# A change to a kernel

A Trainium2 kernel in raw Bass. Each change is traced through the code before it is run; then its result is given, and at the end why.

## The inputs

From the reference program:

~~~python
D_MODEL = 1024
BATCH = 1
SEQ = 512
DEPTH = 2
DEC_BATCH = 8
DEC_SEQ = 16
PAST_LEN = 1024
CHUNK = 64
HEAD_DIM = 64
H_RET = 6
H_SWA = 6
KV_SWA = 2
G_SWA = H_SWA // KV_SWA
H_CA = 4
MIX_WIDTH = (H_RET + H_SWA + H_CA) * HEAD_DIM
SWA_WINDOW = 128
SWA_PREV_CHUNKS = SWA_WINDOW // CHUNK
SWA_ROWS = SWA_PREV_CHUNKS * CHUNK
CA_PREV_CHUNKS = 8
CA_ROWS = CA_PREV_CHUNKS * CHUNK
REL_CLIP = 128
N_REL = 2 * REL_CLIP + 1
D_FF = 2816
CONV_W = 3
EPS = 1e-6
ROPE_BASE = 10000.0
NEG_INF = -1e30
SPLIT_HEADS = (H_RET, H_RET, H_RET, H_RET, H_SWA, KV_SWA, KV_SWA, H_CA, H_CA, H_CA)
SPLIT_SIZES = tuple(h * HEAD_DIM for h in SPLIT_HEADS)
IN_COLS = sum(SPLIT_SIZES)
kernel_name = "hybrid_streaming_encoder_step"
_drawn_inputs = setup_inputs
def setup_inputs(seed: int = 0) -> dict:
    key = jax.random.key(seed)
    ks = jax.random.split(key, 24)
    f32 = jnp.float32
    def nrm(k, shape, scale):
        return jax.random.normal(k, shape, f32) * scale
    swa_rows = min(SWA_ROWS, PAST_LEN)
    ca_rows = min(CA_ROWS, PAST_LEN)
    return {
        "x_prompt": nrm(ks[0], (BATCH, SEQ, D_MODEL), 1.0),
        "x_sample": nrm(ks[1], (DEC_BATCH, DEC_SEQ, D_MODEL), 1.0),
        "cache_swa_k": nrm(ks[2], (DEPTH, DEC_BATCH, swa_rows, KV_SWA, HEAD_DIM), 1.0),
        "cache_swa_v": nrm(ks[3], (DEPTH, DEC_BATCH, swa_rows, KV_SWA, HEAD_DIM), 1.0),
        "cache_ca_k": nrm(ks[4], (DEPTH, DEC_BATCH, ca_rows, H_CA, HEAD_DIM), 1.0),
        "cache_ca_v": nrm(ks[5], (DEPTH, DEC_BATCH, ca_rows, H_CA, HEAD_DIM), 1.0),
        "state_ret": nrm(ks[6], (DEPTH, DEC_BATCH, H_RET, HEAD_DIM, HEAD_DIM), 1.0),
        "state_ffn_conv": nrm(ks[7], (DEPTH, DEC_BATCH, CONV_W - 1, D_FF), 1.0),
        "w_in": nrm(ks[8], (DEPTH, D_MODEL, IN_COLS), D_MODEL ** -0.5),
        "w_out": nrm(ks[9], (DEPTH, MIX_WIDTH, D_MODEL), MIX_WIDTH ** -0.5),
        "attn_sinks": nrm(ks[10], (DEPTH, H_SWA), 0.5),
        "rel_bias_table": nrm(ks[11], (DEPTH, N_REL, H_CA), 0.1),
        "norm_mix": 1.0 + nrm(ks[12], (DEPTH, D_MODEL), 0.01),
        "norm_ffn": 1.0 + nrm(ks[13], (DEPTH, D_MODEL), 0.01),
        "w_gate": nrm(ks[14], (DEPTH, D_MODEL, D_FF), D_MODEL ** -0.5),
        "w_up": nrm(ks[15], (DEPTH, D_MODEL, D_FF), D_MODEL ** -0.5),
        "conv_w": nrm(ks[16], (DEPTH, CONV_W, D_FF), CONV_W ** -0.5),
        "conv_b": nrm(ks[17], (DEPTH, D_FF), 0.01),
        "w_down": nrm(ks[18], (DEPTH, D_FF, D_MODEL), D_FF ** -0.5),
        "norm_final": 1.0 + nrm(ks[19], (D_MODEL,), 0.01),
    }
def setup_inputs(seed=0):
    import zlib
    import numpy as np
    out = dict(_drawn_inputs(seed))
    spreads = {}
    factors = {'attn_sinks': 64.0,
     'rel_bias_table': 4.815,
     'norm_mix': 3.362,
     'norm_ffn': 4.892,
     'conv_b': 7.32,
     'norm_final': 32.353}
    for name, (base, spread) in spreads.items():
        noise = np.random.default_rng([zlib.crc32(name.encode()), seed]).standard_normal(out[name].shape)
        drawn = base * np.exp(spread * noise) if base else spread * noise
        out[name] = jnp.asarray(drawn.astype(out[name].dtype))
    for name, factor in factors.items():
        out[name] = (out[name] * factor).astype(out[name].dtype)
    return out
~~~

## The kernel

This version passes the check below. Parts that the changes do not touch are left out, as marked.

~~~python
import concourse.bass as bass
from concourse import mybir
from contextlib import ExitStack
F32 = mybir.dt.float32
F32R = mybir.dt.float32r
ALU = mybir.AluOpType
ACT = mybir.ActivationFunctionType
AX = mybir.AxisListType
DEPTH, D_MODEL, D_FF, HEAD_DIM = 2, 1024, 2816, 64
SEQ, STREAMS, STEP = 512, 8, 16
P = 128
PROMPT_BLOCKS = SEQ // P
BLOCKS = PROMPT_BLOCKS + 1
SAMPLE = PROMPT_BLOCKS
FRAMES = SEQ + STREAMS * STEP
HALF = FRAMES // 2
HALF_PROMPT, HALF_SAMPLE = SEQ // 2, STREAMS * STEP // 2
KT = D_MODEL // P
GRAIN = 64
H_RET, H_SWA, KV_SWA, G_SWA, H_CA = 6, 6, 2, 3, 4
SWA_CACHE, CA_CACHE = 128, 512
# ... lines 22 to 33 left out
GROUPS, FEATURES, FEATURE_UNIT = 4, 8, 16
# ... lines 35 to 44 left out
FFN_HALVES = 2
# ... lines 46 to 67 left out
class Signal:
    def __init__(self, sem, keys):
        self.sem, self.keys = sem, list(keys)
        self.place = {k: n + 1 for n, k in enumerate(self.keys)}
        self.sent = 0
    def done(self, instruction, key):
# ... lines 74 to 79 stand in the diff
          swa_kt, swa_v, ca_kt, ca_v, ret_state, conv_state, y_out, feat_out, tokv_out, ret_p_out, ret_s_out, conv_out,
          swa_kt_copy, swa_v_copy, ca_kt_copy, ca_v_copy):
    ctx = ExitStack()
    with ctx:
        def sb(name, shape, dt=F32, scope=ctx):
            return scope.enter_context(nc.sbuf_tensor(name, shape, dt))
        def sem(name):
            return ctx.enter_context(nc.semaphore(name))
        def signal(name, keys):
            return Signal(sem(name), keys)
        X = sb("X", [P, KT, FRAMES])
# ... lines 91 to 94 left out
        GAIN = sb("GAIN", [P, DEPTH, 2, KT])
        GAINF = sb("GAINF", [P, KT])
# ... lines 97 to 102 left out
        MEAN = sb("MEAN", [P, H_RET])
        ROOT = sb("ROOT", [GRAIN, 2, HALF // GRAIN])
        RSC = sb("RSC", [P, BLOCKS])
# ... lines 106 to 116 left out
        with ExitStack() as under:
            SQ = sb("SQ", [P, FRAMES], scope=under)
            ACC = sb("ACC", [P, FRAMES], scope=under)
# ... lines 120 to 122 left out
        RS = sb("RS", [P, FRAMES])
        with ExitStack() as ffn:
# ... lines 125 to 129 left out
            YT = sb("YT", [P, FRAMES], scope=ffn)
# ... lines 131 to 135 left out
        F = sb("F", [P, 8, FRAMES])
# ... lines 137 to 143 left out
        MS = sb("MS", [P, 5, P])
# ... lines 145 to 152 left out
        PSUM = ctx.enter_context(nc.psum_tensor("PSUM", [P, 8, 512], F32))
        def const(name):
            return CONST[:, _C[name][0]:_C[name][1]]
        IDENT, ONES = const("ident"), const("ones")
        WINDOW = const("window")
        raw_loaded = [sem(f"raw_loaded{s}") for s in range(2)]
        hi_ready = [sem(f"hi_ready{s}") for s in range(2)]
        lo_ready = [sem(f"lo_ready{s}") for s in range(2)]
        unit_used = [sem(f"unit_used{s}") for s in range(2)]
        const_loaded, once_loaded, gain_loaded = sem("const_loaded"), sem("once_loaded"), sem("gain_loaded")
        SP_X, ACT_X = (2, 3, 5, 7), (1, 4, 6)
        x_loaded = [sem(f"x_loaded{k}") for k in range(KT)]
        sinks_loaded = sem("sinks_loaded")
        ONCE = 16 * 2
        states_loaded, rel_loaded, rel_rows_loaded = sem("states_loaded"), sem("rel_loaded"), sem("rel_rows_loaded")
        swa_loaded, swa_values_loaded = sem("swa_loaded"), sem("swa_values_loaded")
        cak_loaded = [sem(f"cak_loaded{s}") for s in range(2)]
        cav_loaded = [sem(f"cav_loaded{s}") for s in range(2)]
        hist_loaded = sem("hist_loaded")
        copied, attention_stored, tails_stored, y_stored = (sem("copied"), sem("attention_stored"),
                                                            sem("tails_stored"), sem("y_stored"))
        STORES = 4
        state_stored = sem("state_stored")
# ... lines 176 to 181 stand in the diff
        normed_lo = signal("normed_lo", [(n, k) for n in NORMS for k in range(KT)])
        residual = sem("residual")
        RESIDUALS = KT * (1 + FFN_HALVES)
        grouped = signal("grouped", [(g, b) for g in range(GROUPS) for b in range(SAMPLE)])
        token_ready = signal("token_ready", [(g, b) for g in range(GROUPS) for b in range(BLOCKS)])
        in_copied = signal("in_copied", range(FEATURES))
# ... lines 188 to 269 left out
        def bank(key, width=512):
            return PSUM[:, (order[key] + FIRST_BANK) % 8, 0:width]
        sinks_negated = sem("sinks_negated")
# ... lines 273 to 291 left out
        pool_passed, sync_passed = sem("pool_passed"), sem("sync_passed")
        pads_zeroed, hist_placed = sem("pads_zeroed"), sem("hist_placed")
        gate_copied = sem("gate_copied")
        tails_kept = sem("tails_kept")
        tap_done, gelu_done, up_copied = sem("tap_done"), sem("gelu_done"), sem("up_copied")
        conv_step = sem("conv_step")
        product_done = sem("product_done")
        y_hi, y_lo = sem("y_hi"), sem("y_lo")
# ... lines 300 to 306 stand in the diff
        def unit_use(l, n, extra=0):
            return l * SLOT_USES + n // 2 + extra
        def product_wait(engine, l, n, extra=0):
            engine.wait_ge(unit_used[n % 2], CREDIT + unit_use(l, n, extra) + 1)
        def group_bank(g, b):
            return (GROUP_BANK[g] + b) % 8
        def group_wait(engine, l, g, b):
            if b < SAMPLE:
# ... lines 315 to 351 left out
        CA_WIDTH = CA_CACHE + STEP
# ... lines 353 to 361 left out
        def _(sp):
            def load_unit(l, n, source, extra=0, width=KT * P):
                s = n % 2
                sp.wait_ge(lo_ready[s], CREDIT + unit_use(l, n, extra))
                sp.dma_start(RAW[:, s, 0:width], source).then_inc(raw_loaded[s], 16)
            load_unit(0, 0, w_in[0, 0])
            for k in SP_X:
                sp.dma_start(X[:, k, :], x_in[:, k, :]).then_inc(x_loaded[k], 16)
            load_unit(0, 1, w_in[0, 1])
            for k in range(KT):
                sp.wait_ge(x_loaded[k], 16)
                nc.sync.sem_inc(residual, 1)
# ... lines 374 to 380 stand in the diff
                    load_unit(l, n, w_in[l, n, :, 0:unit_width(n)], width=unit_width(n))
                    if n == 10:
                        column_sums.wait(sp, l, "mix")
                        for b2 in range(2):
                            sp.dma_start(CAK[:, b2, :, :], ca_kt[l, b2]).then_inc(cak_loaded[b2], 16)
                    if n == 11:
                        for b2 in range(2):
                            sp.dma_start(CAV[:, b2, :, :], ca_v[l, b2]).then_inc(cav_loaded[b2], 16)
                rotary_step.wait(sp, l, (SAMPLE, 4))
                sp.dma_start(STAB[:, :], rel_rows[l]).then_inc(rel_rows_loaded, 16)
                ret_done.wait(sp, l, ("out", SAMPLE))
                sp.dma_start(TAB[:, :, :], rel[l]).then_inc(rel_loaded, 16)
                def load_keys(r):
                    att_done.wait(sp, l, ("cas scores", r - 1, 1))
                    for b2 in range(2):
                        sp.dma_start(CAK[:, b2, :, :], ca_kt[l, 2 * r + b2]).then_inc(cak_loaded[b2], 16)
                def load_values(r):
                    att_done.wait(sp, l, ("cas out", r - 1))
                    for b2 in range(2):
                        sp.dma_start(CAV[:, b2, :, :], ca_v[l, 2 * r + b2]).then_inc(cav_loaded[b2], 16)
                load_keys(1)
                load_keys(2)
                product_wait(sp, l, IN_UNITS - 1)
                sp.dma_start(SWK[:, :, :], swa_kt[l]).then_inc(swa_loaded, 16)
                load_values(1)
                load_keys(3)
                sp.dma_start(SWV[:, :, :], swa_v[l]).then_inc(swa_values_loaded, 16)
# ... lines 408 to 411 left out
                sp.wait_ge(attention_stored, 16 * STORES * (l + 1))
                sp.sem_inc(sync_passed, 1)
                sp.wait_ge(residual, l * RESIDUALS + KT + 1)
                sp.dma_start(HIST[:, :, :, :], conv_state[l]).then_inc(hist_loaded, 16)
                with sp.Fori(0, FFN_HALVES) as h:
                    with sp.Fori(0, FF_HALF) as f:
                        for j in range(2):
                            load_unit(l, FFN_UNIT + j, w_gu[l, h, f, j], extra=h * FFN_EXTRA + f)
                    with sp.Fori(0, KT) as m:
                        for j in range(2):
                            load_unit(l, DOWN_UNIT + j, w_down[l, h, m, j, :, 0:DOWN_SPLIT[j] * P],
# ... lines 423 to 436 stand in the diff
                    squares_step.done(nc.gpsimd.tensor_tensor((SQ if k else ACC)[:, :], X[:, k, :], X[:, k, :],
                                                              ALU.mult), (name, max(2 * k - 1, 0)))
                    if k:
                        squares_step.wait(pool, l, (name, 2 * k - 1))
                        squares_step.done(nc.gpsimd.tensor_tensor(ACC[:, :], ACC[:, :], SQ[:, :], ALU.add),
                                          (name, 2 * k))
            def rotate(l, b):
# ... lines 444 to 449 left out
                d0 = _C["decay"][0] + 12 * int(b == SAMPLE)
# ... lines 451 to 453 left out
                rotary_step.done(nc.gpsimd.tensor_tensor(a[:, :, 0:half], x[:, :, half:], table("sin", 0, half),
                                                         ALU.mult), (b, 0))
                rotary_step.done(nc.gpsimd.tensor_tensor(a[:, :, half:], x[:, :, 0:half], table("sin", half, half),
                                                         ALU.mult), (b, 1))
                rotary_step.wait(pool, l, (b, 1))
                rotary_step.done(nc.gpsimd.tensor_tensor(x, x, table("cos", 0, HEAD_DIM), ALU.mult), (b, 2))
                rotary_step.wait(pool, l, (b, 2))
                rotary_step.done(nc.gpsimd.tensor_tensor(x, x, a, ALU.add), (b, 3))
                rotary_step.wait(pool, l, (b, 3))
# ... lines 463 to 470 stand in the diff
                    rotate(l, b)
                zeroed.done(nc.gpsimd.memset(SPREAD[:, 0:H_RET * P], 0.0), "retention")
                ret_done.wait(pool, l, ("out", SAMPLE))
# ... lines 474 to 481 left out
                token_ready.wait(pool, l, (2, SAMPLE))
# ... lines 483 to 496 left out
                in_copied.wait(pool, l, FEATURES - 1)
                token_ready.wait(pool, l, (VALUES, SAMPLE))
                pool.dma_start(feat_out[l], F[:, :, :]).then_inc(attention_stored, 16)
# ... lines 500 to 510 left out
                def ffn_tile(t):
# ... lines 512 to 521 left out
                    nc.gpsimd.tensor_tensor(prompt_of(YT[:, :]), prompt_of(UT[:, :]),
                                            halves(CT[:, 0:SEQ]), ALU.mult).then_inc(product_done, 1)
                    ct_streams = bass.AP(tensor=CT[:, :].tensor, offset=CT[:, CONV_ROW:].offset,
                                         ap=[CT[:, :].ap[0], [4 * CONV_STREAM, 2], [CONV_STREAM, 4], [1, STEP]])
                    nc.gpsimd.tensor_tensor(
                        sample_of(YT[:, :]).rearrange("p a (b t) -> p a b t", t=STEP),
                        sample_of(UT[:, :]).rearrange("p a (b t) -> p a b t", t=STEP),
                        ct_streams, ALU.mult).then_inc(product_done, 1)
# ... lines 530 to 534 left out
                for out, src in ((swa_kt_copy, swa_kt), (swa_v_copy, swa_v)):
                    pool.dma_start(out[l], src[l]).then_inc(copied, 16)
                with pool.Fori(2 * STREAMS, FF_TILES) as t:
                    ffn_tile(t)
# ... lines 539 to 545 stand in the diff
        @block.scalar
        def _(act):
            def hi(l, n, extra=0, width=KT * P):
                s = n % 2
# ... lines 550 to 552 left out
                nc.scalar.activation(WH[:, s, 0:width], RAW[:, s, 0:width], ACT.Copy).then_inc(hi_ready[s], 1)
            def norm(l, name):
                column_sums.wait(act, l, name)
                if name == "mix":
                    nc.scalar.activation(RSC[:, :], PSUM[:, 7, 0:BLOCKS], ACT.Sqrt, bias=const("eps"),
                                         scale=1.0 / D_MODEL)
# ... lines 559 to 561 left out
            def norm_hi(l, name, which, first_residual, tiles=range(KT)):
                for k in tiles:
                    xh = norm_tile(name, k)[0]
                    act.wait_ge(residual, first_residual + k + 1 - KT)
                    normed_hi.done(nc.scalar.activation(xh, X[:, k, :], ACT.Copy,
                                                        scale=GAIN[:, bass.ds(l, 1), which, k:k + 1]
                                                        .rearrange("p a b -> p (a b)")), (name, k))
            def take_qk(l, b):
                turned.wait(act, l, b)
                cols = slice(P * b, P * b + P)
# ... lines 572 to 579 left out
            def take_group(l, g):
                for b in range(BLOCKS):
                    group_wait(act, l, g, b)
                    parts = ((0, 1, ACT.Copy), (1, 4, ACT.Silu)) if g == 2 else ((0, GROUP_WIDTH[g] // P, ACT.Copy),)
                    for first, end, function in parts:
                        last = nc.scalar.activation(T[:, b, 4 * g + first:4 * g + end, :],
                                                    PSUM[:, group_bank(g, b), P * first:P * end]
                                                    .rearrange("p (s n) -> p s n", n=P),
                                                    function, scale=RSC[:, b:b + 1])
# ... lines 589 to 632 left out
            def take_turns(l, u):
                kind, i = u
                for m, k in enumerate(turn_jobs(u)):
                    att_done.wait(act, l, k)
                    if kind == "swa":
                        count, _ = swa_keys(i)
# ... lines 639 to 647 left out
                        src, dst = bank(k, w), TURNED[:, i % 2, 512 * m:512 * m + w]
                    out_act.done(nc.scalar.activation(dst, src, ACT.Copy), k)
            act.dma_start(X[:, 0, :], x_in[:, 0, :]).then_inc(x_loaded[0], 16)
# ... lines 651 to 656 stand in the diff
            norm_hi(0, "mix", 0, KT, [1])
            hi(0, 1)
# ... lines 659 to 664 stand in the diff
            act.dma_start(GAINF[:, :], gain_final).then_inc(once_loaded, 16)
            act.dma_start(CONVP[:, :, :, :], conv_par).then_inc(once_loaded, 16)
# ... lines 667 to 672 stand in the diff
                        rstd_ready.wait(act, l, "mix columns")
                    for g in range(GROUPS):
                        if n == GROUP_UNIT[g] + KT // SLABS:
# ... lines 676 to 700 left out
                for b, a in MIX_JOBS:
                    att_done.wait(act, l, ("mix", b, a))
# ... lines 703 to 716 left out
                for h in range(FFN_HALVES):
                    with act.Fori(0, FF_HALF) as f:
# ... lines 719 to 726 left out
                        nc.scalar.activation(CT[:, :], GP[:, 2:], ACT.Copy, scale=par(2)).then_inc(tap_done, 1)
# ... lines 728 to 733 left out
                        nc.scalar.activation(YH[:, f, :], YT[:, :], ACT.Copy).then_inc(y_hi, 1)
                    following = h == FFN_HALVES - 1 and l < DEPTH - 1
                    for m in range(KT - 1):
                        for j in range(2):
                            hi(l, DOWN_UNIT + 2 + j, h * FFN_EXTRA + m, DOWN_SPLIT[j] * P)
                        if following:
                            norm_hi(l + 1, "mix", 0, (l + 1) * RESIDUALS + KT, [m])
                    if h < FFN_HALVES - 1:
                        for j in range(2):
                            hi(l, FFN_UNIT + j, FFN_EXTRA)
                    if following:
# ... lines 745 to 750 stand in the diff
                else:
                    act.wait_ge(half_added, DEPTH * FFN_HALVES)
                cols = slice(HALF * a, HALF * (a + 1))
                nc.scalar.activation(UT[:, cols], X[:, KT - 1, cols], ACT.Square).then_inc(last_square, 1)
            for a in range(2):
# ... lines 756 to 761 stand in the diff
                s = n % 2
                dve.wait_ge(hi_ready[s], unit_use(l, n, extra) + 1)
                nc.vector.tensor_tensor(WL[:, s, 0:width], RAW[:, s, 0:width], WH[:, s, 0:width].bitcast(F32),
                                        ALU.subtract).then_inc(lo_ready[s], 1)
            def reciprocal_root(l, name):
                root_ready.wait(dve, l, name)
                rstd_ready.done(nc.vector.reciprocal(RS[:, :], RS[:, :]), name)
            def norm_lo(l, name, which, first_residual, tiles=range(KT)):
                for k in tiles:
                    xh, xl = norm_tile(name, k)
                    dve.wait_ge(residual, first_residual + k + 1 - KT)
                    normed_hi.wait(dve, l, (name, k))
                    normed_lo.done(nc.vector.scalar_tensor_tensor(out=xl, in0=X[:, k, :],
# ... lines 775 to 798 left out
            def prompt_state(l, i):
                key = ("state", i)
                ret_done.wait(dve, l, key)
                for h2 in range(2):
                    rows, cols = slice(64 * h2, 64 * h2 + 64), slice(64 * h2, 64 * h2 + 64)
# ... lines 804 to 840 left out
            def spread_keys(l, h):
                if h == 3:
                    ret_done.wait(dve, l, ("out", SAMPLE))
# ... lines 844 to 861 left out
            def retention_variance(l):
                var = VAR[:, :, :].rearrange("p b h -> p (b h)")
                ret_stat.wait(dve, l, (SAMPLE, 4))
# ... lines 865 to 869 left out
            def retention_step(l, f):
# ... lines 871 to 882 left out
                if f == 5:
# ... lines 884 to 887 left out
                    in_copied.wait(dve, l, 1)
# ... lines 889 to 914 left out
            def place_swa_queries(l):
                zeroed.wait(dve, l, "swa queries")
                for g in range(G_SWA):
                    for kv in range(KV_SWA):
                        rows = slice(64 * kv, 64 * kv + 64)
                        c = (kv * G_SWA + g) * STEP
                        last = nc.vector.tensor_copy(QS[rows, :, c:c + STEP],
                                                     F[rows, SWA_Q + g, SEQ:].rearrange("p (b t) -> p b t", t=STEP))
                queries_spread.done(last, "swa")
            def take_scores(l, u):
                kind, i = u
                if kind == "swa":
                    count, w0 = swa_keys(i)
                    scores = PS[:, :].rearrange("p (h n) -> p h n", h=H_SWA)[:, :, w0:]
                    for k in score_jobs(u):
                        att_done.wait(dve, l, k)
                        _, _, kv, g = k
# ... lines 932 to 971 left out
                else:
                    p = sample_probs(i)
                    for a, k in enumerate(score_jobs(u)):
                        att_done.wait(dve, l, k)
                        cols = slice(CA_CACHE, CA_WIDTH) if a else slice(0, CA_CACHE)
# ... lines 977 to 1044 left out
            for l in range(DEPTH):
                for n in range(2, IN_UNITS):
                    lo(l, n, width=unit_width(n))
                    if n == 4:
                        root_ready.wait(dve, l, "mix")
# ... lines 1050 to 1052 left out
                    if n == 8:
                        states_zeroed.done(nc.vector.memset(SP[:, :, :, :], 0.0), "states")
                        rstd_ready.wait(dve, l, "mix")
                        states_zeroed.wait(dve, l, "states")
                    if n == 9 and l == 0:
                        dve.wait_ge(sinks_loaded, 32)
                        nc.vector.tensor_scalar(NSINK[:, :, :], SINK[:, :, :], -1.0, None, ALU.mult)\
                            .then_inc(sinks_negated, 1)
                        nc.vector.tensor_scalar(NSINKR[0:SWA_ROWS, :], SINKR[0:SWA_ROWS, :], -1.0, None, ALU.mult)\
                            .then_inc(sinks_negated, 1)
                        dve.wait_ge(sinks_negated, 2)
                    if 0 <= n - 1 - FEATURE_UNIT < FEATURES:
                        retention_step(l, n - 1 - FEATURE_UNIT)
# ... lines 1066 to 1073 stand in the diff
                    for v in ATT_UNITS[n + 3:n + 4]:
                        take_scores(l, v)
                    if n + 2 != SWA_SAMPLE:
# ... lines 1077 to 1082 stand in the diff
                    if n == CAS_BACK:
                        att_done.wait(dve, l, ("cas back",))
                        for h2 in range(2):
                            rows = slice(64 * h2, 64 * h2 + 64)
                            src = bank(("cas back",)).rearrange("p (b a h t) -> p h a b t", b=STREAMS, a=2, h=2)[rows, h2]
                            last = nc.vector.tensor_copy(MS[rows, 3:5, :].rearrange("p a (b t) -> p a b t", t=STEP), src)
                        take(l, ("cas back",), last)
                mixed_hi.wait(dve, l, "sample")
                mixed_sample_lo.done(nc.vector.tensor_tensor(mixed_cols(XNL, SAMPLE, 3, 5), MS[:, :, :],
                                                             mixed_cols(XNH, SAMPLE, 3, 5).bitcast(F32), ALU.subtract),
                                     "sample")
                for b, a in MIX_JOBS:
                    key, n = ("mix", b, a), 4 if b < SAMPLE else 3
# ... lines 1096 to 1099 left out
                for m in range(KT):
                    product_wait(dve, l, OUT_UNIT + m)
                    b = 2 * (m % 2)
                    nc.vector.tensor_tensor(halves(X[:, m, :]), PSUM[:, b:b + 2, 0:HALF], halves(X[:, m, :]), ALU.add)\
                        .then_inc(residual, 1)
# ... lines 1105 to 1113 left out
                for h in range(FFN_HALVES):
                    with dve.Fori(0, FF_HALF) as f:
# ... lines 1116 to 1125 left out
                        nc.vector.tensor_tensor(halves(GP[:, 2:CONV_ROW]), prompt_sums(0), prompt_of(RS[:, :]),
                                                ALU.mult).then_inc(gate_copied, 1)
                        nc.vector.tensor_tensor(streams[:, :, :, 2:], sample_sums(0)
                                                .rearrange("p a (b t) -> p a b t", t=STEP),
                                                sample_of(RS[:, :]).rearrange("p a (b t) -> p a b t", t=STEP),
                                                ALU.mult).then_inc(gate_copied, 1)
                        dve.wait_ge(tap_done, n + 1)
                        nc.vector.scalar_tensor_tensor(out=CT[:, :], in0=GP[:, 1:1 + CONV_OUT], scalar=par(1),
                                                       in1=CT[:, :], op0=ALU.mult, op1=ALU.add).then_inc(conv_step, 1)
                        dve.wait_ge(conv_step, CREDIT + 2 * n + 1)
                        nc.vector.scalar_tensor_tensor(out=CT[:, :], in0=GP[:, 0:CONV_OUT], scalar=par(0),
                                                       in1=CT[:, :], op0=ALU.mult, op1=ALU.add).then_inc(conv_step, 1)
# ... lines 1138 to 1145 left out
                    def add_down(m, parity):
# ... lines 1147 to 1149 left out
                        nc.vector.tensor_tensor(x, PSUM[:, b:b + 2, 0:HALF], x, ALU.add).then_inc(residual, 1)
# ... lines 1151 to 1164 left out
                    for a in range(2):
                        cols = slice(HALF * a, HALF * (a + 1))
                        if a:
                            product_wait(dve, l, DOWN_UNIT + 1, h * FFN_EXTRA + KT - 1)
                        nc.vector.tensor_tensor(X[:, KT - 1, cols], PSUM[:, 6 + a, 0:HALF], X[:, KT - 1, cols], ALU.add)\
                            .then_inc(residual if a else half_added, 1)
                    if h < FFN_HALVES - 1:
                        lo(l, FFN_UNIT + 1, FFN_EXTRA)
                    if following:
                        lo(l + 1, 1)
                        norm_lo(l + 1, "mix", 0, (l + 1) * RESIDUALS + KT, [KT - 1])
            diagonals = [RS[0:GRAIN, HALF * a:HALF * (a + 1)].rearrange("p (j n) -> p j n", n=GRAIN) for a in range(2)]
            shape = [GRAIN, HALF // GRAIN, GRAIN]
            for a in range(2):
# ... lines 1179 to 1181 left out
                nc.vector.tensor_tensor(diagonals[a], IDENT[0:GRAIN, 0:GRAIN].rearrange("p (o n) -> p o n", o=1)
                                        .to_broadcast(shape), spread(ROOT[:, a, :], shape), ALU.mult)\
                    .then_inc(final_diagonal, 1)
# ... lines 1185 to 1191 stand in the diff
        @block.tensor
        def _(pe):
            def product_by_half(l, n, parts, b, extra, tiles, first, half_done):
                s = n % 2
                pe.wait_ge(lo_ready[s], CREDIT + unit_use(l, n, extra) + 1)
                for a in range(2):
                    for k in range(tiles):
                        xh, xl = parts(first + k)
                        for w, x in ((WH, xh), (WH, xl), (WL, xh)):
                            last = nc.tensor.matmul(PSUM[:, b + a, 0:HALF], w[:, s, P * k:P * (k + 1)],
                                                    x[:, HALF * a:HALF * (a + 1)], start=False,
                                                    stop=k == tiles - 1 and w is WL)
# ... lines 1204 to 1225 left out
            def sum_columns(l, name):
                pe.wait_ge(const_loaded, 16)
                squares_step.wait(pe, l, (name, 2 * KT - 2))
                first = {"mix": 5, "ffn": 4}[name]
                if name == "mix":
                    for b in range(BLOCKS):
                        nc.tensor.matmul(PSUM[:, 7, b:b + 1], block_cols(ACC[:, :], b), ONES[:, 0:1],
                                         start=True, stop=True)
                for a in range(2):
                    last = nc.tensor.matmul(PSUM[:, first + a, 0:HALF], ONES, ACC[:, HALF * a:HALF * (a + 1)],
                                            start=True, stop=True)
# ... lines 1237 to 1243 stand in the diff
                    if b >= 3:
                        token_ready.wait(pe, l, (0, b - 3))
                elif g == 2:
# ... lines 1247 to 1285 left out
            def retention_scores(l, b):
                cols = slice(P * b, P * b + P)
# ... lines 1288 to 1307 left out
            def retention_out(l, b):
                sample = b == SAMPLE
                cols = slice(P * b, P * b + P)
# ... lines 1311 to 1316 left out
                else:
                    token_ready.wait(pe, l, (VALUES, SAMPLE))
# ... lines 1319 to 1335 left out
            def retention_sample_state(l, a):
# ... lines 1337 to 1339 left out
                else:
                    in_copied.wait(pe, l, FEATURES - 2)
# ... lines 1342 to 1349 left out
            def retention_step(l, f):
# ... lines 1351 to 1360 left out
                if f == 6:
                    ret_act.wait(pe, l, ("out", SAMPLE))
# ... lines 1363 to 1367 left out
            def scores(l, u):
                kind, i = u
                if kind == "swa":
                    count, w0 = swa_keys(i)
                    for g, n in ((0, 2), (2, 1)):
                        keys = [("swa scores", i, kv, g) for kv in range(KV_SWA)]
# ... lines 1374 to 1442 left out
            def outs(l, u):
                kind, i = u
                for a, key in enumerate(out_jobs(u)):
# ... lines 1446 to 1471 left out
                    else:
                        for b2 in range(2):
                            pe.wait_ge(cav_loaded[b2], 16 * (4 * l + i + 1))
                        for tb in range(5):
                            for b2 in range(2):
                                for pair in range(2):
                                    r0 = 32 * (2 * b2 + pair)
                                    c = P * tb + r0
                                    v = (CAV[:, b2, tb, P * pair:P * (pair + 1)] if tb < 4
                                         else T[:, SAMPLE, CA_V + pair, :])
                                    last = mm(bank(key, P)[r0:r0 + 32], TURNED[:, i % 2, c:c + 32], v, start=tb == 0, stop=tb == 4)
# ... lines 1483 to 1488 stand in the diff
                        token_products(l, g, kk, (lambda k: normed_lo.wait(pe, l, ("mix", k))) if g == 0 else None,
                                       sums=g == 0 and kk == 3)
                turn(l, 0)
                token_ready.wait(pe, l, (VALUES, 2))
                for f in range(FEATURES):
                    for e in range(f):
                        if FEATURE_BANK[e] == FEATURE_BANK[f] and FEATURE_BANK[f] not in FEATURE_BANK[e + 1:f]:
                            in_copied.wait(pe, l, e)
                    if FEATURE_BANK[f] == 6:
                        qk_ready.wait(pe, l, SAMPLE)
# ... lines 1499 to 1502 left out
                in_copied.wait(pe, l, FEATURES - 1)
# ... lines 1504 to 1528 left out
                def mixed_ready(k):
                    if k % 4 == 0:
                        out_dve.wait(pe, l, ("mix", SAMPLE, 0) if k == 0 else ("mix", SAMPLE - 1, 1))
                for m in range(KT):
                    if m >= 2:
                        pe.wait_ge(residual, l * RESIDUALS + KT + m - 1)
# ... lines 1535 to 1541 left out
                pe.wait_ge(residual, l * RESIDUALS + 2 * KT - 1)
                gate(0, 0, ready=lambda k: normed_lo.wait(pe, l, ("ffn", k)))
                sum_columns(l, "ffn")
                up(0, 0)
                for h in range(FFN_HALVES):
# ... lines 1547 to 1549 left out
                    with pe.Fori(0, KT // 2) as m2:
                        pe.wait_ge(y_lo, CREDIT + l * FF_TILES + h * FF_HALF + DOWN_SPLIT[0])
                        for j in range(2):
                            extra = h * FFN_EXTRA + 2 * m2 + j
                            b = 4 + 2 * j
                            pe.wait_ge(residual, l * RESIDUALS + KT + KT + KT * h + 2 * m2 + j - 1)
# ... lines 1556 to 1563 left out
            squares_step.wait(pe, DEPTH, ("mix", 2 * KT - 4))
            for a in range(2):
                pe.wait_ge(last_square, a + 1)
                for j in range(HALF // GRAIN):
                    c = HALF * a + GRAIN * j
                    nc.tensor.matmul(PSUM[0:GRAIN, a, j:j + 1], ACC[:, c:c + GRAIN], ONES[:, 0:1], start=True, stop=False)
                    last = nc.tensor.matmul(PSUM[0:GRAIN, a, j:j + 1], UT[:, c:c + GRAIN], ONES[:, 0:1],
                                            start=False, stop=True)
                last.then_inc(final_sums, 1)
            for a in range(2):
                pe.wait_ge(final_diagonal, a + 1)
                nc.tensor.matmul(PSUM[:, 2 + a, 0:HALF], ONES[0:GRAIN, :], RS[0:GRAIN, HALF * a:HALF * (a + 1)],
                                 start=True, stop=True).then_inc(final_rstd, 1)
def _constants():
    import numpy as np
    f32 = np.float32
    c = np.zeros((P, N_CONST), f32)
    p = np.arange(P)
    def put(name, value):
        c[:, _C[name][0]:_C[name][1]] = np.asarray(value, f32).reshape(P, -1)
# ... lines 1584 to 1608 left out
def kernel(x_prompt, x_sample, cache_swa_k, cache_swa_v, cache_ca_k, cache_ca_v, state_ret, state_ffn_conv, w_in,
# ... lines 1610 to 1613 left out
    L, S = DEPTH, STREAMS
# ... lines 1615 to 1617 left out
    def tiles(w, n):
# ... lines 1619 to 1709 left out
~~~

## The check

Each version is built for the chip and then run in the instruction-level simulator with its race detector on. The run must end, and the outputs must be finite and agree with the reference within bounds. A version can fail by a data race, a semaphore race, a deadlock, NaN or inf, wrong values, a read of memory that it has not written, or a refusal by the build. The simulator fills memory that was never written with NaN and refuses most reads of bytes that still belong to an earlier tile.

## Change 1, to the kernel above

~~~diff
--- before.py
+++ after.py
@@ -74,6 +74,10 @@
         assert self.keys[self.sent % len(self.keys)] == key, (self.keys[self.sent % len(self.keys)], key)
         self.sent += 1
         return instruction.then_inc(self.sem, 1)
+    def reach(self, instruction, key):
+        steps = self.place[key] - self.sent % len(self.keys)
+        self.sent += steps
+        return instruction.then_inc(self.sem, steps)
     def wait(self, engine, layer, key):
         engine.wait_ge(self.sem, layer * len(self.keys) + self.place[key])
 def build(nc, x_in, consts, w_in, w_out, w_gu, w_down, gains, gain_final, conv_par, sinks, sinks_rows, rel, rel_rows,
@@ -176,6 +180,7 @@
         NORMS = ("mix", "ffn")
         squares_step = signal("squares_step", [(n, k) for n in NORMS for k in range(2 * KT - 1)])
         column_sums = signal("column_sums", NORMS)
+        head_zeros, head_square, head_added = sem("head_zeros"), sem("head_square"), sem("head_added")
         root_ready = signal("root_ready", NORMS)
         rstd_ready = signal("rstd_ready", ("mix columns", "mix", "ffn"))
         normed_hi = signal("normed_hi", [(n, k) for n in NORMS for k in range(KT)])
@@ -300,7 +305,8 @@
         half_product, half_added = sem("half_product"), sem("half_added")
         last_square, final_sums, final_root = sem("last_square"), sem("final_sums"), sem("final_root")
         final_inverse, final_diagonal, final_rstd = sem("final_inverse"), sem("final_diagonal"), sem("final_rstd")
-        final_ready = sem("final_ready")
+        final_ready, final_copied, final_shared = sem("final_ready"), sem("final_copied"), sem("final_shared")
+        DVE_TILES, POOL_TILES = (0, 1, 2, 3, 7), (4, 5, 6)
         block = ctx.enter_context(nc.Block())
         def halves(ap):
             return ap.rearrange("p (a n) -> p a n", a=2)
@@ -374,7 +380,8 @@
             for l in range(DEPTH):
                 for n in range(2 if l else 0):
                     load_unit(l, n, w_in[l, n])
-                squares_step.wait(sp, l, ("mix", 0))
+                if l:
+                    squares_step.wait(sp, l, ("mix", 0))
                 sp.wait_ge(residual, l * RESIDUALS + KT)
                 sp.dma_start(ST[:, :, :, :], ret_state[l]).then_inc(states_loaded, 16)
                 for n in range(2, IN_UNITS):
@@ -423,14 +430,14 @@
                                       extra=h * FFN_EXTRA + m, width=DOWN_SPLIT[j] * P)
             for a in range(2):
                 cols = slice(HALF * a, HALF * (a + 1))
-                for k in range(0, KT, 2):
-                    sp.wait_ge(final_ready, KT * a + k + 2)
-                    sp.dma_start(y_out[:, k:k + 2, cols], X[:, k:k + 2, cols]).then_inc(y_stored, 16)
-            sp.wait_ge(y_stored, 16 * KT)
+                for k, n in ((0, 2), (2, 2), (7, 1)):
+                    sp.wait_ge(final_ready, len(DVE_TILES) * a + min(k + n, len(DVE_TILES)))
+                    sp.dma_start(y_out[:, k:k + n, cols], X[:, k:k + n, cols]).then_inc(y_stored, 16)
+            sp.wait_ge(y_stored, 16 * 8)
         @block.gpsimd
         def _(pool):
-            def squares(l, name, first_residual, tiles=KT):
-                for k in range(tiles):
+            def squares(l, name, first_residual, tiles=range(KT)):
+                for k in tiles:
                     pool.wait_ge(residual, first_residual + k + 1 - KT)
                     if k >= 1:
                         squares_step.wait(pool, l, (name, 2 * k - 2))
@@ -463,8 +470,18 @@
                 rotary_step.done(nc.gpsimd.tensor_tensor(x, x, decay, ALU.mult), (b, 4))
             for s in (tails_kept, product_done):
                 nc.gpsimd.sem_inc(s, CREDIT)
+            nc.gpsimd.memset(MS[:, :, :], 0.0).then_inc(head_zeros, 1)
+            normed_lo.wait(pool, 0, ("mix", KT - 1))
+            for k in range(1, KT - 1):
+                pool.wait_ge(head_square, k + 1)
+                if k > 1:
+                    pool.wait_ge(head_added, k - 1)
+                last = nc.gpsimd.tensor_tensor(ACC[:, :], F[:, 0, :] if k == 1 else ACC[:, :], F[:, k, :], ALU.add)
+                if k < KT - 2:
+                    last.then_inc(head_added, 1)
+            squares_step.reach(last, ("mix", 2 * KT - 4))
             with pool.Fori(0, DEPTH) as l:
-                squares(l, "mix", l * RESIDUALS + KT)
+                squares(l, "mix", l * RESIDUALS + KT, [KT - 1])
                 pool.wait_ge(const_loaded, 16)
                 for b in range(BLOCKS):
                     token_ready.wait(pool, l, (1, b))
@@ -539,7 +556,12 @@
                 pool.wait_ge(tails_kept, CREDIT + 2 * FF_TILES * (l + 1))
                 pool.dma_start(conv_out[l], TAIL[:, :, :]).then_inc(tails_stored, 16)
                 pool.wait_ge(tails_stored, 16 * (l + 1))
-            squares(DEPTH, "mix", DEPTH * RESIDUALS + KT, tiles=KT - 1)
+                squares(l + 1, "mix", (l + 1) * RESIDUALS + KT, range(KT - 1))
+            for a in range(2):
+                cols = slice(HALF * a, HALF * (a + 1))
+                pool.wait_ge(final_copied, len(POOL_TILES) + a + 1)
+                for k in POOL_TILES:
+                    nc.gpsimd.tensor_tensor(X[:, k, cols], X[:, k, cols], YT[:, cols], ALU.mult).then_inc(final_shared, 1)
             pool.wait_ge(copied, 16 * (2 * STREAMS + 2) * DEPTH)
             pool.wait_ge(attention_stored, 16 * STORES * DEPTH)
             pool.wait_ge(state_stored, 16 * DEPTH)
@@ -651,6 +673,11 @@
             act.dma_start(GAIN[:, :, :, :], gains).then_inc(gain_loaded, 16)
             for k in ACT_X:
                 act.dma_start(X[:, k, :], x_in[:, k, :]).then_inc(x_loaded[k], 16)
+            act.wait_ge(head_zeros, 1)
+            nc.scalar.activation(MEAN[:, 0:1], MS[:, 0, 0:1], ACT.Copy)
+            def head_squares(tiles):
+                for k in tiles:
+                    nc.scalar.activation(F[:, k, :], X[:, k, :], ACT.Square).then_inc(head_square, 1)
             act.wait_ge(gain_loaded, 16)
             norm_hi(0, "mix", 0, KT, [0])
             hi(0, 0)
@@ -659,6 +686,7 @@
             norm_hi(0, "mix", 0, KT, range(2, 4))
             act.dma_start(CONST[:, :], consts).then_inc(const_loaded, 16)
             norm_hi(0, "mix", 0, KT, range(4, KT))
+            head_squares(range(3))
             act.dma_start(SINK[:, :, :], bass.AP(tensor=sinks.tensor, offset=sinks.offset,
                                                  ap=[[0, P], [1, DEPTH * H_SWA]])).then_inc(sinks_loaded, 16)
             act.dma_start(SINKR[0:SWA_ROWS, :], sinks_rows).then_inc(sinks_loaded, 16)
@@ -667,6 +695,8 @@
             for l in range(DEPTH):
                 for n in range(2, IN_UNITS):
                     hi(l, n, width=unit_width(n))
+                    if l == 0 and n in (2, 3):
+                        head_squares(range(2 * n - 1, 2 * n + 1))
                     if n == 4:
                         act.wait_ge(const_loaded, 16)
                         norm(l, "mix")
@@ -745,6 +775,10 @@
                         for n in range(2):
                             hi(l + 1, n)
                         norm_hi(l + 1, "mix", 0, (l + 1) * RESIDUALS + KT, [KT - 1])
+            nc.scalar.activation(RSC[:, 0:1], ONES[:, 0:1], ACT.Sqrt)
+            for k in POOL_TILES:
+                squares_step.wait(act, DEPTH, ("mix", 2 * k))
+                nc.scalar.activation(X[:, k, :], X[:, k, :], ACT.Copy, scale=GAINF[:, k:k + 1]).then_inc(final_copied, 1)
             for a in range(2):
                 if a:
                     act.wait_ge(residual, DEPTH * RESIDUALS + KT)
@@ -756,6 +790,13 @@
                 act.wait_ge(final_sums, a + 1)
                 nc.scalar.activation(ROOT[:, a, :], PSUM[0:GRAIN, a, 0:HALF // GRAIN], ACT.Sqrt,
                                      bias=const("eps")[0:GRAIN], scale=1.0 / D_MODEL).then_inc(final_root, 1)
+            for a in range(2):
+                act.wait_ge(final_rstd, a + 1)
+                nc.scalar.activation(YT[:, HALF * a:HALF * (a + 1)], PSUM[:, 2 + a, 0:HALF], ACT.Copy).then_inc(final_copied, 1)
+            for a in range(2):
+                cols = slice(HALF * a, HALF * (a + 1))
+                act.wait_ge(final_shared, len(POOL_TILES) * (a + 1))
+                act.dma_start(y_out[:, 4:7, cols], X[:, 4:7, cols]).then_inc(y_stored, 16)
         @block.vector
         def _(dve):
             def lo(l, n, extra=0, width=KT * P):
@@ -1066,8 +1107,6 @@
                 retention_step(l, FEATURES - 1)
                 take_scores(l, ATT_UNITS[2])
                 finish_retention(l)
-                in_copied.wait(dve, l, FEATURES - 2)
-                place_swa_queries(l)
                 for n, u in enumerate(ATT_UNITS):
                     if n + 2 == SWA_SAMPLE:
                         finish_probs(l, ATT_UNITS[n + 2])
@@ -1077,6 +1116,9 @@
                         for v in ATT_UNITS[n + 2:n + 3]:
                             finish_probs(l, v)
                     take_out(l, u)
+                    if n == 1:
+                        in_copied.wait(dve, l, FEATURES - 2)
+                        place_swa_queries(l)
                     if n == OUT_WEIGHTS:
                         for m in range(2):
                             lo(l, OUT_UNIT + m)
@@ -1185,7 +1227,7 @@
             for a in range(2):
                 cols = slice(HALF * a, HALF * (a + 1))
                 dve.wait_ge(final_rstd, a + 1)
-                for k in range(KT):
+                for k in DVE_TILES:
                     nc.vector.scalar_tensor_tensor(out=X[:, k, cols], in0=X[:, k, cols], scalar=GAINF[:, k:k + 1],
                                                    in1=PSUM[:, 2 + a, 0:HALF], op0=ALU.mult, op1=ALU.mult)\
                         .then_inc(final_ready, 1)
@@ -1237,7 +1279,8 @@
                 column_sums.done(last, name)
             def group_bank_free(l, g, b):
                 if g == 0:
-                    pe.wait_ge(residual, l * RESIDUALS + KT - 1)
+                    if b == SAMPLE:
+                        pe.wait_ge(residual, l * RESIDUALS + KT - 1)
                 elif g == 1:
                     if b == 0:
                         root_ready.wait(pe, l, "mix")
@@ -1483,6 +1526,9 @@
                     att_done.done(last, key)
             for s in unit_used:
                 nc.tensor.sem_inc(s, CREDIT)
+            pe.wait_ge(head_zeros, 1)
+            for _ in range(6):
+                nc.tensor.matmul(PSUM[:, 6, :], MS[:, 0, :], MS[:, 0:4, :].rearrange("p a n -> p (a n)"), start=True, stop=True)
             with pe.Fori(0, DEPTH) as l:
                 for g in range(GROUPS):
                     for kk in range(KT // SLABS):
~~~

### Trace

1. Hunks in order.
- `Signal.reach`: one increment of `steps` on `self.sem`.
- New semaphores `head_zeros`, `head_square`, `head_added`, `final_copied`, `final_shared`; `DVE_TILES` (0,1,2,3,7), `POOL_TILES` (4,5,6).
- SP: the `squares_step ("mix",0)` wait is dropped at l=0.
- SP stores: X tiles (0,1), (2,3), (7) per half, with new `final_ready` thresholds; `y_stored` 128.
- `squares` takes a tile list.
- Pool head: memset of MS, adds of F[:,0..6] into ACC, `reach`; the loop squares tile 7 only.
- Pool tail: `squares(l+1, 0..6)` inside the Fori; X[4..6] times YT.
- ACT: Copy MS→MEAN, `head_squares` into F, Sqrt into RSC[:,0:1], X[4..6] scaled by GAINF, PSUM banks 2,3 copied into YT, store of X[:,4:7].
- DVE: `place_swa_queries` moved to n==1; final scaling over DVE_TILES.
- PE: residual wait only for b==SAMPLE; six matmuls into bank 6.

2. `squares_step` counts. There are 30 keys; ("mix",k) has place k+1.
- `reach` to ("mix",12): steps = 13−0 = 13, sent = 13.
- `squares(l,"mix",[7])` waits ("mix",12) = 30l+13, then sends ("mix",13) and ("mix",14). keys[13] is ("mix",13), so the assert holds.
- The ffn squares bring sent to 30, and the trailing `squares(l+1, range(7))` sends keys 0..12, reaching 43.
- At run time trip 0 ends at 43 and trip 1 waits 30+13 = 43. Trip 1 ends at 73.
- PE's `squares_step.wait(pe, DEPTH, ("mix", 2*KT-4))` needs 60+13 = 73. The counts agree.
- The jump from 0 to 13 is one increment. With SP's l=0 wait removed, the printed waits at layer 0 start at 13.

3. Head chain: can it block?
- ACT issues `head_squares(range(3))`, then n=2 gives range(3,5) and n=3 gives range(5,7): tiles 0..6, `head_square` = 7.
- Pool at k waits k+1, at most 7. `head_added` is raised at k=1..5 and waited for at k−1 ≤ 5. k=6 carries only `reach`.
- Pool first waits `normed_lo ("mix",7)`, which needs `norm_hi` of tiles 4..7; ACT issues these before any head square.
- hi(0,2) and hi(0,3) depend on lines 550–552, left out. Sums come at g==0, kk==3, after units 0..2, so hi(0,3) precedes them.
- X reads by `head_squares` follow ACT's `act.wait_ge(residual, first_residual + k + 1 - KT)` up to 8, which SP raises only after each `x_loaded`. No cycle forms.

4. F, ACC and the dropped SP wait.
- F[0..6] is written by ACT before the pool reads it, ordered by `head_square`.
- Later F writers, at the features, follow `column_sums` and so follow the pool adds.
- ACC lives in scope `under`, so its bytes are reused; what overlays it is in lines left out.
- The ST load still waits `residual` ≥ 8, and the CAK load waits `column_sums`.

5. SP final stores. DVE raises `final_ready` in the order 0,1,2,3,7, five per half.
- (0,2): 5a+2, covers tiles 0,1.
- (2,2): 5a+4, covers tiles 2,3.
- (7,1): min(8,5) = 5, so 5a+5, covers tile 7.
- `y_stored`: 6 SP DMAs plus 2 ACT DMAs = 128, matching `16 * 8`.

6. X[4..6] tail.
- ACT waits 60+2k+1 (69, 71, 73). Key 2k is the add that follows the square of X[k], and that square follows the residual wait, so the in-place scale is after the last read and after DVE's write.
- `final_copied` counts 1..3 for the scales, 4 and 5 for the YT halves. Pool waits 3+a+1 = 4, 5, which covers both X and YT.
- `final_shared` 3 and 6 gate the ACT stores.
- GAINF arrives on `once_loaded`; ACT's own wait for it is not printed, and the chain through two layers lies between.
- YT's earlier readers are ACT's YH copy and the DVE low part, finished before the last down products that precede `final_rstd`.

7. PSUM banks 2 and 3 at the end: do two engines touch one bank at once?
- PE writes `PSUM[:, 2 + a, 0:HALF]` and raises `final_rstd` to a+1.
- ACT: `act.wait_ge(final_rstd, a + 1)`, then reads `PSUM[:, 2 + a, 0:HALF]`, all 128 partitions, 320 columns.
- DVE: `dve.wait_ge(final_rstd, a + 1)`, then five `scalar_tensor_tensor` with `in1=PSUM[:, 2 + a, 0:HALF]`.
- For a=0 both are released by the same increment of `final_rstd` to 1. DVE has no wait on `final_copied` in that loop, and ACT has no wait on `final_ready`. The same holds for a=1 on bank 3.
- Before the change DVE was the only reader of these banks here.
- The Trainium skill, "PSUM — Partial Sum Buffer", states that a ScalarE read and a VectorE read on the same bank and quadrant at once raise `PSUM_COLLISION`, and that colliding readers mostly get wrong data. Nothing orders this pair on any schedule: a bank conflict.

8. ACT dummy writes.
- `MEAN[:, 0:1]` is read from MS after `head_zeros`; it carries no increment, but later ACT increments precede DVE's retention use of MEAN. MS is fully memset, so no unwritten bytes are read.
- The Sqrt into `RSC[:, 0:1]` comes after the last layer; its last ACT readers (`take_group`) are followed by many waits on their consumers. ONES was loaded under `const_loaded`.

9. PE warm-up. Six matmuls [128,128]×[128,512] fp32 fill exactly one bank, with start=True. They wait `head_zeros` and have no reader. The same skill page states that matmuls start and complete in program order, so later bank-6 writes follow them. Later MS writers come after PE products that complete after the warm-up.

10. Remaining places.
- `group_bank_free` g==0: the old wait 24l+7 asks for all but the last residual add of the previous layer. For b<4, the callback `normed_lo.wait(pe, l, ("mix", k))` follows residual 24l+k+1, so at k=0 only 24l+1−... of the new layer's count minus nothing: for l=1 `norm_lo` waits first_residual+k+1−KT = 24+k+1 = 25 at k=0, already above 24l+... only partly, since 25 < 31. The down sums use banks 4..7; GROUP_BANK is left out, so whether b<4 avoids them cannot be read.
- `place_swa_queries` now comes after `take_scores(ATT_UNITS[4])`; the unit order is left out, and PE's wait on `queries_spread` is unchanged.
- `(l + 1) * RESIDUALS` on a Fori register has the same form as `16 * (l + 1)` in that loop, an expression on the register.

11. Weighing. Counts in steps 2, 3, 5 and 6 close. Step 10 rests on lines left out. The unordered ACT and DVE reads of banks 2 and 3 in step 7 stand on printed lines and are present on every schedule. The forecast is a PSUM bank conflict reported as a race at the final scaling; a pass remains possible only if the detector lets two readers share a bank.

Verdict before the run: it fails with a data race (chance of passing: 40 in 100).

### Result

The version failed with a data race.

~~~text
PsumBankConflict: PSUM bank conflict (core 0): Activation READ(PSUM) and the earlier DVE READ(PSUM) both use PSUM bank 2, partitions 0-31, and nothing orders them: the earlier instruction is DVE instruction #1001 and engine Activation is only synchronized with DVE instructions through #994.
Prior Instruction I-3800 : DVE TensorScalarPtr out=[dt.float32@X_set+4480:[[5120, 128], [1, 320]]] in=[dt.float32@X_set+4480:[[5120, 128], [1, 320]], dt.float32@GAINF_set+7:[[8, 128], [1, 1]], dt.float32@PSUM_set+1024:[[4096, 128], [1, 320]]] op0=AluOpType.mult reverse0=False op1=AluOpType.mult reverse1=False apply_transpose=False is_tensor_scalar_addr=False is_scalar_tensor_tensor=True is_tensor_tensor_scan=False negate_second_output=False  update:S[final_ready]++1
Current Instruction I-2235 : ACT Activation wait:S[final_rstd]>=1 out=[dt.float32@YT_set:[[640, 128], [1, 320]]] in=[dt.float32@PSUM_set+1024:[[4096, 128], [1, 320]], 0, 1, 0] func=ActivationFunctionType.Copy  update:S[final_copied]++1
~~~

## Trying a fix

Step 7 found this. The message's PSUM bank 2 is a=0: DVE #1001, the tile-7 scaling (X_set+4480, GAINF_set+7), against the ACT copy into YT; ACT is synchronized only through #994. DVE must wait for that copy by `final_copied`, 4 then 5, which mends bank 3 too.

~~~diff
--- before.py
+++ after.py
@@ -1228,4 +1228,5 @@
                 cols = slice(HALF * a, HALF * (a + 1))
                 dve.wait_ge(final_rstd, a + 1)
+                dve.wait_ge(final_copied, len(POOL_TILES) + a + 1)
                 for k in DVE_TILES:
                     nc.vector.scalar_tensor_tensor(out=X[:, k, cols], in0=X[:, k, cols], scalar=GAINF[:, k:k + 1],
~~~

ACT raises `final_copied` three times for X[4..6], then once per YT half, so 4 and 5 place each DVE read after ACT's read of the same bank. ACT's copies need only `final_rstd`, whose diagonals DVE issues before this loop, so no cycle forms. While ACT reads bank 3, DVE reads bank 2. The remaining risk is a hidden fault in the pool multiplication or the last stores, whose printed counts close. Chance of passing: 90 in 100.

The patched version passed the check.

The run confirms that the added wait clears the conflict on bank 2 and that no later check fails; the patched version was not run on a chip. The patch cures the fault: DVE reads bank `2 + a` only after ACT's copy of it. It gives up the overlap of that copy with DVE's scaling of the same half. An ACT wait on `final_ready` could order the pair too, but would hold back the pool's share. No hunk was tested alone.

## Why change 1 failed

The rule is on the Trainium skill page "PSUM — Partial Sum Buffer", and the check enforces it: two engines may not use one bank and quadrant at once, reads against reads included. Before the change, DVE was the only printed reader of these banks after `final_rstd`.

A chip could be harmed too, where the two reads overlap in time: the page reports `PSUM_COLLISION` (status 1004) and mostly wrong read data for an overlapping ScalarE and VectorE read (not run for this kernel).

The trace in hindsight. Step 7 decided it, with the right pair, banks, semaphore and rule.

Resting on left-out lines or a guess: step 3 ("after units 0..2"), step 4 (what overlays ACC, the later writers of F), step 6 (the GAINF wait, YT's earlier readers), step 8 (DVE's use of MEAN), step 9 (the later writers of MS) and step 10 (`GROUP_BANK`, the unit order). Step 10's sentence on `group_bank_free` breaks off, though 25 and 31 recount correctly.

The message settles step 11's doubt: the detector refuses two unordered readers of one bank. The patched version keeps the narrowed residual wait and the moved `place_swa_queries`, so the simulator accepts both; on the chip, not run.

To carry over. When work that reads a PSUM result is split across ScalarE and VectorE, check whether both readers wait only on the producer's semaphore: two reads of one bank and quadrant can collide unless a wait, or a chain of waits, orders them, or they use different banks or quadrants.
